# A change to a kernel

A Trainium2 kernel in raw Bass. Each change is traced through the code before it is run; then its result is given, and at the end why.

## The inputs

From the reference program:

~~~python
D_MODEL = 2048
BATCH = 1
SEQ = 256
DEPTH = 1
DEC_BATCH = 8
DEC_SEQ = 16
PAST_LEN = 256
CHUNK = 64
SWA_WIDTH = D_MODEL // 2
GLA_WIDTH = D_MODEL - SWA_WIDTH
SWA_HEAD_DIM = 64
SWA_HEADS = SWA_WIDTH // SWA_HEAD_DIM
SWA_KV_HEADS = max(1, SWA_HEADS // 8)
SWA_GROUP = SWA_HEADS // SWA_KV_HEADS
WINDOW = 128
WINDOW_CHUNKS = WINDOW // CHUNK
BAND = (WINDOW_CHUNKS + 1) * CHUNK
GLA_HEADS = 4
GLA_DV = GLA_WIDTH // GLA_HEADS
GLA_DK = GLA_DV // 2
GLA_GATE_RANK = 16
GLA_GATE_NORM = 16.0
GLA_BLOCK = 16
N_GROUPS = 4
EXPERTS_PER_GROUP = 8
N_EXPERTS = N_GROUPS * EXPERTS_PER_GROUP
TOP_K = 2
EXPERT_HIDDEN = D_MODEL // 4
MOE_BLOCK = 128
N_MOD = 6
EPS = 1e-6
NEG_INF = -1e30
IN_SIZES = (SWA_HEADS * SWA_HEAD_DIM, SWA_KV_HEADS * SWA_HEAD_DIM, SWA_KV_HEADS * SWA_HEAD_DIM,
            GLA_HEADS * GLA_DK, GLA_HEADS * GLA_DK, GLA_HEADS * GLA_DV, GLA_HEADS * GLA_DV,
            GLA_GATE_RANK)
D_IN = sum(IN_SIZES)
~~~

The reference program's inputs, by name, type and shape:

~~~text
x_prompt: float32 [1, 256, 2048]
x_sample: float32 [8, 16, 2048]
cache_swa_k: float32 [1, 8, 128, 2, 64]
cache_swa_v: float32 [1, 8, 128, 2, 64]
state_gla: float32 [1, 8, 4, 128, 256]
c_prompt: float32 [1, 2048]
c_sample: float32 [8, 2048]
g_mix_norm: float32 [1, 2048]
g_ffn_norm: float32 [1, 2048]
w_ada: float32 [1, 2048, 12288]
b_ada: float32 [1, 12288]
w_in: float32 [1, 2048, 4368]
attn_sinks: float32 [1, 16]
w_gla_gate: float32 [1, 16, 512]
b_gla_gate: float32 [1, 512]
g_gla_norm: float32 [1, 256]
w_out: float32 [1, 2048, 2048]
w_router_group: float32 [1, 2048, 4]
b_router_group: float32 [1, 4]
w_router_expert: float32 [1, 2048, 32]
b_router_expert: float32 [1, 32]
w_expert_gate: float32 [1, 32, 2048, 512]
w_expert_up: float32 [1, 32, 2048, 512]
w_expert_down: float32 [1, 32, 512, 2048]
g_final: float32 [2048]
~~~

## The kernel

This version passes the check below. Parts that the changes do not touch are left out, as marked.

~~~python
from contextlib import ExitStack
import concourse.bass as bass
from concourse import mybir
from concourse.alu_op_type import AluOpType as ALU
ACT = mybir.ActivationFunctionType
AX = mybir.AxisListType
F32 = mybir.dt.float32
I32 = mybir.dt.int32
U32 = mybir.dt.uint32
P = 128
D = 2048
KC = D // P
NT = 3
TOK = NT * P
NMOD = 6
DEC_B, DEC_T = 8, 16
WIN, CHUNK, HD = 128, 64, 64
SWA_H, SWA_KV = 16, 2
DK, DV, GH, GB = 128, 256, 4, 16
NE, GRP, EPG = 32, 4, 8
HID = 512
W = 64
NOVER = 2 * TOK // W
QN = 512
EPS = 1e-6
BIG = 4096.0
NEG = -1e30
COL_KV, COL_QB, COL_VB, COL_AB = 1024, 1280, 2304, 4352
PRE = 8
RING = 12
U_ADA0 = 0
U_KVA = 2 * KC
U_T = U_KVA + 3
U_V = U_T + 48
U_OUT = U_V + 48
U_MOE = U_OUT + 16
UE = 12
def wait_count(eng, sem, n):
    if not isinstance(n, int) or n > 0:
        eng.wait_ge(sem, n)
def peeled(eng, body, times, chain=None, per=0):
    body(0)
    if chain:
        chain.loop_from_one(per)
    with eng.Fori(1, times) as i:
        if chain:
            chain.enter(i, per)
        body(i)
        if chain:
            chain.leave(times)
class Chain:
    def __init__(self, eng, sem):
        self.eng, self.sem, self.n, self.extra, self.at = eng, sem, 0, 0, 0
    def __call__(self, ins):
        ins.then_inc(self.sem, 1)
        self.n += 1
        self.eng.wait_ge(self.sem, self.extra + self.n)
    def count(self, ins):
        ins.then_inc(self.sem, 1)
        self.n += 1
    def wait(self):
        self.eng.wait_ge(self.sem, self.extra + self.n)
    def loop_from_one(self, per):
        self.n -= per
    def enter(self, i, per):
        self.at, self.per, self.extra = self.n, per, i * per
    def leave(self, times):
        assert self.n - self.at == self.per, (self.n - self.at, self.per)
        self.n, self.extra = self.at + times * self.per, 0
def encoder_step(nc, A, O, stop_at=99):
    with ExitStack() as ctx:
        def sb(name, shape, dt=F32):
            return ctx.enter_context(nc.sbuf_tensor(name, shape, dt))
        def sem(name):
            return ctx.enter_context(nc.semaphore(name))
        ring = sb("ring", [P, RING * D])
        xbuf = sb("xbuf", [P, NT * D])
        hbuf = sb("hbuf", [P, KC * TOK])
        zbuf = sb("zbuf", [P, 16 * TOK])
        dbuf = sb("dbuf", [P, 2 * D])
        kva = sb("kva", [P, NT, 256])
        modr = sb("modr", [P, NMOD, QN])
        low = sb("low", [P, 1024])
        abT = low[:, 0:TOK]
        wgate = low[:, 512:1024]
        gheadb = sb("gheadb", [P, DV])
# ... lines 87 to 98 left out
        rs = sb("rs", [P, 3, 4])
        rt = low[:, 0:NT * 256].rearrange("p (t c) -> p t c", t=NT)
        gtab = sb("gtab", [P, NE + 1])
        stab = sb("stab", [P, NE])
        dest_i = sb("dest_i", [P, 2 * NT], I32)
        tok_i = sb("tok_i", [P, 2 * NT], I32)
        gate = sb("gate", [P, 2, NT])
        ov_f = hbuf[0:1, 4096:5120]
        ov_i = sb("ov_i", [1, 64], I32)
        cur = sb("cur", [P, 8, 1], I32)
        gcur, scur, ocur_i = cur[:, 0:2, :], cur[:, 2:4, :], cur[:, 4, :]
        ocur = stat[:, 56:60].unsqueeze(2)
        bank = [ctx.enter_context(nc.psum_tensor(f"bank{i}", [P, QN], F32)) for i in range(8)]
        h2_dram = nc.dram_tensor("h2_rows", (2 * TOK, D // 2), F32, kind="Internal").ap()
        y_dram = nc.dram_tensor("y_rows", (4 * TOK, D // 2), F32, kind="Internal").ap()
        slots_dram = nc.dram_tensor("slot_table", (NE * TOK + P, 1), I32, kind="Internal").ap()
        def unit(s):
            return ring[:, s * D:(s + 1) * D]
# ... lines 117 to 142 left out
        PT = dbuf[:, 3072:4096].rearrange("p (u n) -> p u n", u=2)
# ... lines 144 to 149 left out
        AT = arena[:, 4096:4608]
# ... lines 151 to 156 left out
        kflat = kva[:, :, :].rearrange("p t c -> p (t c)")
        wr = kflat[:, 0:576].rearrange("p (k c) -> p k c", k=KC)
        br = kflat[:, 576:612]
        tab_a = hbuf[:, 5120:5152].bitcast(I32)
        tab_f = hbuf[:, 5152:5248].rearrange("p (q e) -> p q e", q=3)
        gbc = dbuf[:, :].rearrange("p (q c) -> p q c", q=2)
        mul_tmp = zbuf[:, 0:1536].rearrange("p (u c) -> p u c", u=NT)
        h2 = [zbuf[:, 2048:4096], zbuf[:, 4096:6144]]
        sq_tmp = zbuf[:, 2048:6144]
        x1_parts = stat[:, 8:20].rearrange("p (t b) -> p t b", t=NT)
        xg = [zbuf[:, 1024 * u:1024 * u + 1024] for u in range(2)]
        xeT = [zbuf[:, 2048 + 1024 * u:3072 + 1024 * u].rearrange("p (c q s) -> p c q s", c=8, q=2)
               for u in range(2)]
        ysb = [zbuf[:, 4096 + 1024 * u:5120 + 1024 * u] for u in range(2)]
        sg = [hbuf[:, 256 * u:256 * u + 256] for u in range(2)]
        hid = [hbuf[:, 512 + 256 * u:768 + 256 * u] for u in range(2)]
        hidT = [hbuf[:, 1024 + 256 * u:1280 + 256 * u].rearrange("p (c q s) -> p c q s", c=2, q=2)
                for u in range(2)]
        gfin = hbuf[:, 2048:4096]
        yk = [ring[:, 4096 * t:4096 * t + 4096].rearrange("p (k d) -> p k d", k=2) for t in range(NT)]
        sqf = ring[:, 12288:14336]
        loaded = [sem(f"loaded{s}") for s in range(RING)]
        unit_used = sem("unit_used")
        x_in, c_in, small_in, cache_in, bias_in = (sem(n) for n in ("x_in", "c_in", "small_in", "cache_in", "bias_in"))
        ident_ready, gate_zero, consts = sem("ident_ready"), sem("gate_zero"), sem("consts")
        c_exp, cT_ps, cT_sb = sem("c_exp"), sem("cT_ps"), sem("cT_sb")
        xsq, xn, xT_ps, xT_sb = sem("xsq"), sem("xn"), sem("xT_ps"), sem("xT_sb")
        mods, modT_ps, modT_sb = sem("mods"), sem("modT_ps"), sem("modT_sb")
        h_prompt, h_sample = sem("h_prompt"), sem("h_sample")
        ev_a, ev_v = sem("ev_a"), sem("ev_v")
        kv_out, vnew_in = sem("kv_out"), sem("vnew_in")
        kdup_sb, kT_ps, kT_sb = sem("kdup_sb"), sem("kT_ps"), sem("kT_sb")
        sc_ps, sc_sb, nm_sb, p_exp, p_sb = sem("sc_ps"), sem("sc_sb"), sem("nm_sb"), sem("p_exp"), sem("p_sb")
        pT_ps, pT_sb, o_ps, o_sb = sem("pT_ps"), sem("pT_sb"), sem("o_ps"), sem("o_sb")
        lg_ps, lg_abs, lg_ln, lg_sb = sem("lg_ps"), sem("lg_abs"), sem("lg_ln"), sem("lg_sb")
        cum_ps, cum_exp, qk_sb, a_ps, a_sb = sem("cum_ps"), sem("cum_exp"), sem("qk_sb"), sem("a_ps"), sem("a_sb")
        s_in = [sem("s_in0"), sem("s_in1")]
        s_st = [sem("s_st0"), sem("s_st1")]
        kv_ps, s_new, inter, sp_out = sem("kv_ps"), sem("s_new"), sem("inter"), sem("sp_out")
        osq, r_exp, og_sb, ogT_ps, ogT_sb = sem("osq"), sem("r_exp"), sem("og_sb"), sem("ogT_ps"), sem("ogT_sb")
        gbc_ps, gbc_sb = sem("gbc_ps"), sem("gbc_sb")
        x_in2, x1, x1sq, x1sum = sem("x_in2"), sem("x1"), sem("x1sq"), sem("x1sum")
        bc_ps, h2_v = sem("bc_ps"), sem("h2_v")
        h2_out = [sem("h2_out0"), sem("h2_out1"), sem("h2_out2")]
        h2T_ps, h2T_sb, logit_ps = sem("h2T_ps"), sem("h2T_sb"), sem("logit_ps")
        g_exp, rank_rdy, rank_ps, dest_rdy = sem("g_exp"), sem("rank_rdy"), sem("rank_ps"), sem("dest_rdy")
        slots_init, slots_set, slots_in, tabs = sem("slots_init"), sem("slots_set"), sem("slots_in"), sem("tabs")
        ov_rdy, xg_zero, gfin_in = sem("ov_rdy"), sem("xg_zero"), sem("gfin_in")
        gat = [sem("gat0"), sem("gat1")]
        sct = [sem("sct0"), sem("sct1")]
        eT_ps, eT_v, eT_a = sem("eT_ps"), sem("eT_v"), sem("eT_a")
        gu_ps, gu_exp, hid_sb, hT_ps, hT_sb = sem("gu_ps"), sem("gu_exp"), sem("hid_sb"), sem("hT_ps"), sem("hT_sb")
        y_v, y_a, moe_done, y_gated = sem("y_v"), sem("y_a"), sem("moe_done"), sem("y_gated")
        yk_in = [sem("yk_in0"), sem("yk_in1"), sem("yk_in2")]
        fin_rs, fin_mul = sem("fin_rs"), sem("fin_mul")
        fin_sum, fin_sq, fin_rdy, fin_out = sem("fin_sum"), sem("fin_sq"), sem("fin_rdy"), sem("fin_out")
        rlog, rstd = sem("rlog"), sem("rstd")
        ocur_rdy = sem("ocur_rdy")
        ocur_in, router_in = sem("ocur_in"), sem("router_in")
        ch_v, ch_a, ch_p, ch_r = sem("ch_v"), sem("ch_a"), sem("ch_p"), sem("ch_r")
        w_ada, w_in, w_out = A["w_ada"][0], A["w_in"][0], A["w_out"][0]
        ada_v = w_ada.rearrange("(k p) (m c) -> p k m c", p=P, m=NMOD)
        in_v = w_in.rearrange("(k p) c -> p k c", p=P)
        out_v = w_out.rearrange("(k p) c -> p k c", p=P)
        eg_v = A["w_expert_gate"][0].rearrange("e (k p) f -> p e k f", p=P)
        eu_v = A["w_expert_up"][0].rearrange("e (k p) f -> p e k f", p=P)
        ed_v = A["w_expert_down"][0].rearrange("e (k p) d -> p e k d", p=P)
        st_v = A["state_gla"][0].rearrange("b h k v -> b k h v")
        so_v = O["gla_state_sample"][0].rearrange("b h k v -> b k h v")
        yout = [O["y_prompt"][0, 0:P, :], O["y_prompt"][0, P:2 * P, :],
                O["y_sample"].rearrange("b t d -> (b t) d")]
        y_rows = y_dram.rearrange("(k t p g) c -> t p k (g c)", k=2, t=NT, g=2)
        h2_rows = h2_dram.rearrange("(t p g) c -> t p (g c)", t=NT, g=2)
        H2_STEPS = [(q, t, q) for q in range(4) for t in range(2)] + [(4 + q, 2, q) for q in range(4)]
        LOGIT_BANK = (2, 5, 2)
        GATE_BANKS = ((3, 4, 6, 7), (0, 1, 6, 7))
        def steps_done(n):
            return 2 * n if n <= 4 else 4 + n
        def kv_bank(i, h):
            return (2, 0)[i % 2] + h // 2
        def loads_before(s):
            return len(range(s, U_MOE, PRE)) if s < PRE else 0
        block = ctx.enter_context(nc.Block())
        @block.sync
        def _(sp):
            sp.dma_start(crow[0:1, :], A["c_prompt"]).then_inc(c_in, 16)
            sp.dma_start(crow[1:9, :], A["c_sample"]).then_inc(c_in, 16)
            for t in range(2):
                sp.dma_start(x[:, t, :], A["x_prompt"][0, t * P:(t + 1) * P, :]).then_inc(x_in, 16)
            sp.dma_start(x[:, 2, :], A["x_sample"].rearrange("b t d -> (b t) d")).then_inc(x_in, 16)
            def fetch(n, src, dst=None, shift=0):
                if n >= PRE:
                    sp.wait_ge(unit_used, n - PRE + 1 + shift)
                dst = unit(n % PRE) if dst is None else dst
                sp.dma_start(dst, src).then_inc(loaded[n % PRE], 16)
            def quad(s):
                return unit(s).rearrange("p (k c) -> p k c", k=4)
# ... lines 254 to 262 left out
            for first, col, step in ((U_T, 0, COL_QB), (U_V, COL_VB, 2 * QN)):
                with sp.Fori(0, 2) as a:
                    n = first
                    for b in range(2):
# ... lines 267 to 270 left out
                        for k in range(8 * b, 8 * b + 8):
                            fetch(n, ada_v[:, k, bass.ds(a + (2 if first == U_T else 4), 1), :]
                                  .rearrange("p m c -> p (m c)"), None, 24 * a)
                            n += 1
            with sp.Fori(0, 2) as a:
# ... lines 276 to 325 left out
        def _(pool):
# ... lines 327 to 375 left out
            g.iota(iota_e[:, :], [[1, NE]], base=0, channel_multiplier=0, allow_small_or_imprecise_dtypes=True)
            g.iota(token[:, :, :], [[TOK, 2], [P, NT]], base=0, channel_multiplier=1, allow_small_or_imprecise_dtypes=True)
            link(g.iota(tok_i[:, :], [[TOK, 2], [P, NT]], base=0, channel_multiplier=1))
            link(g.memset(half[0:64, :], 0.0))
            link(g.memset(half[64:128, :], 1.0))
# ... lines 381 to 385 left out
            for q in range(4):
                g.dma_start(bias[32 * q:32 * q + 32, :, :], bv[q:q + 1].broadcast_to([32, NMOD, QN])).then_inc(bias_in, 16)
                g.dma_start(grow[32 * q:32 * q + 32, 0:1, :], gm[q:q + 1].broadcast_to([32, 1, QN])).then_inc(bias_in, 16)
                g.dma_start(grow[32 * q:32 * q + 32, 1:2, :], gf[q:q + 1].broadcast_to([32, 1, QN])).then_inc(bias_in, 16)
            pool.wait_ge(gate_zero, 1)
            for q in range(4):
                g.dma_start(wgate[32 * q:32 * q + 16, :], A["w_gla_gate"][0]).then_inc(small_in, 16)
            g.dma_start(wgate[16:17, :], A["b_gla_gate"]).then_inc(small_in, 16)
            g.dma_start(gheadb[:, :], A["g_gla_norm"].broadcast_to([P, DV])).then_inc(small_in, 16)
            g.dma_start(sinkb[:, :], A["attn_sinks"].broadcast_to([P, SWA_H])).then_inc(small_in, 16)
            sk = A["attn_sinks"].rearrange("a (j h u) -> u h a j", j=SWA_KV, u=2)
            for u in range(2):
                for h in range(4):
                    r = 64 * u + 16 * h
                    g.dma_start(sinks_s[r:r + 16, :], sk[u, h].broadcast_to([16, SWA_KV]),
                                allow_slow_non_contiguous=True).then_inc(small_in, 16)
            ck = A["cache_swa_k"][0].rearrange("b w j c -> w b j c")
# ... lines 403 to 421 left out
            g.dma_start(wr[:, :, GRP:], A["w_router_expert"][0].rearrange("(k p) c -> p k c", p=P)).then_inc(router_in, 16)
            g.dma_start(br[:, 0:GRP], A["b_router_group"].broadcast_to([P, GRP])).then_inc(router_in, 16)
            g.dma_start(br[:, GRP:], A["b_router_expert"].broadcast_to([P, NE])).then_inc(router_in, 16)
            for b in range(DEC_B):
                u = b % 2
# ... lines 427 to 450 left out
            pool.wait_ge(slots_init, 16)
            pool.wait_ge(dest_rdy, 1)
            for c in range(2 * NT):
                g.indirect_dma_start(slots_dram, bass.IndirectOffsetOnAxis(dest_i[:, c:c + 1].bitcast(U32), 0),
                                     tok_i[:, c:c + 1], None).then_inc(slots_set, 16)
            pool.wait_ge(slots_set, 16 * 2 * NT)
            tv = slots_dram[0:NE * TOK].rearrange("(e s) a -> s (e a)", e=NE)
            for q in range(2):
                g.dma_start(tab_a[64 * q:64 * q + 64, :], tv[0:W, :], allow_slow_non_contiguous=True).then_inc(slots_in, 16)
            for t in range(NT):
                pool.wait_ge(h2_out[t], 16)
            pool.wait_ge(logit_ps, NT)
            g.dma_start(gfin, A["g_final"].unsqueeze(0).broadcast_to([P, D])).then_inc(gfin_in, 16)
            for u in range(2):
                link(g.memset(xg[u], 0.0))
            pool.wait_ge(tabs, 1)
            rows_max, pairs_max = pool.to_reg(2 * TOK - 1), pool.to_reg(4 * TOK - 1)
            def settle(c):
                link.count(g.tensor_tensor(stat[0:1, 60 + c:61 + c], stat[0:1, 62:63], stat[0:1, 62:63], ALU.add))
            def gather(idx, u):
                settle(0)
                g.indirect_dma_start(xg[u], None, h2_dram, bass.IndirectOffsetOnAxis(idx.bitcast(U32), 0),
                                     bounds_check=rows_max, oob_is_err=False).then_inc(gat[u], 16)
            def scatter(idx, u):
                settle(1)
                g.indirect_dma_start(y_dram, bass.IndirectOffsetOnAxis(idx.bitcast(U32), 0), ysb[u], None,
                                     bounds_check=pairs_max, oob_is_err=False).then_inc(sct[u], 16)
            link(g.memset(cur[:, :, :], 0))
            def column(out, tab, c):
                link(g.tensor_copy(out, tab[:, bass.ds(c, 1)]))
            column(gcur[:, 0, :], gtab, 0)
            gather(gcur[:, 0, :], 0)
            def expert_rows(i):
                for u in range(2):
                    wait_count(pool, eT_ps, 2 * i + u)
                    column(gcur[:, 1 - u, :], gtab, 2 * i + (u + 1))
                    gather(gcur[:, 1 - u, :], 1 - u)
                    pool.wait_ge(y_v, 2 * i + (u + 1))
                    pool.wait_ge(y_a, 2 * i + (u + 1))
                    column(scur[:, u, :], stab, 2 * i + u)
                    scatter(scur[:, u, :], u)
# ... lines 492 to 498 left out
            with pool.If(n_over > 0):
                with pool.Fori(0, n_over) as i:
                    link.enter(i, 2)
                    at = pool.value_load(ov_i[0:1, bass.ds(i + 1 + NOVER, 1)], min_val=0, max_val=NE * TOK)
                    for q in range(2):
                        g.dma_start(cur[64 * q:64 * q + 64, 4, :], slots_dram[bass.ds(at, W), :]).then_inc(ocur_in, 16)
# ... lines 505 to 525 left out
        def _(pe):
# ... lines 527 to 533 left out
            def x_T(n):
                t, q = n // 4, n % 4
                pe.wait_ge(xn, t + 1)
                if n >= 2:
                    pe.wait_ge(xT_sb, n - 1)
                for k in range(4):
                    last = tr(bank[6 + n % 2][:, k * P:(k + 1) * P], x[:, t, (4 * q + k) * P:(4 * q + k + 1) * P], ident[:, :])
                last.then_inc(xT_ps, 1)
            def landed(n, extra=0):
                pe.wait_ge(loaded[n % PRE], 16 * (n // PRE + 1) + extra)
            def ada(b, n, k, extra=0):
                landed(n, extra)
                for q in range(4):
                    last = mm(bank[b][32 * q:32 * q + 32, :], cT[:, k, :], unit(n % PRE)[:, q * QN:(q + 1) * QN],
                              start=(k == 0), stop=(k == KC - 1))
                last.then_inc(unit_used, 1)
# ... lines 550 to 562 left out
            def h_chunk(k):
                pe.wait_ge(h_prompt, k + 1)
                pe.wait_ge(h_sample, 2 * (k // 4) + 2)
# ... lines 566 to 694 left out
            def gate_logits(t):
                mm(bank[2][:, :], abT[:, t * P:(t + 1) * P], wgate, start=True, stop=True).then_inc(lg_ps, 1)
            def cumulated(t):
                pe.wait_ge(lg_sb, t + 1)
                if t:
                    pe.wait_ge(s_new, 8 * t)
                for h in range(GH):
                    mm(bank[1][:, h * P:(h + 1) * P], lg[:, h * P:(h + 1) * P], tri_les[:, :], start=True, stop=True)
                mm(bank[2][:, :], tri_gts[:, :], lg, start=True, stop=True)
                for h in range(GH):
                    last = tr(bank[3][:, h * P:(h + 1) * P], zT[:, 12 + h, t * P:(t + 1) * P], ident[:, :])
                last.then_inc(cum_ps, 1)
            gate_logits(0)
            cumulated(0)
            for t in range(NT):
# ... lines 710 to 720 left out
                def outer(i):
                    q = slice(32 * (i // 2), 32 * (i // 2) + 32)
                    for h in range(GH):
                        last = mm(bank[kv_bank(i, h)][:, (h % 2) * DV:(h % 2 + 1) * DV], kk[q, i % 2, h * P:(h + 1) * P],
                                  vr[q, 0, t, h * DV:(h + 1) * DV], start=True, stop=True)
                    last.then_inc(kv_ps, 1)
                outer(0)
                for i in range(8):
                    B = 8 * t + i
# ... lines 730 to 735 left out
                    if t < 2:
                        S = Sp[B % 2]
                    else:
                        pe.wait_ge(s_in[u], 16 * (i // 2 + 1))
                        S = Sin[u]
# ... lines 741 to 752 left out
            def spread(m, banks, before):
                for kind in range(2):
                    for q in range(4):
                        if kind:
                            pe.wait_ge(gbc_sb, before + q + 1)
                        r = slice(32 * q, 32 * q + 32)
                        mm(bank[banks[q]][:, :], sel[r, kind, :], modr[r, m, :], start=True, stop=True).then_inc(gbc_ps, 1)
# ... lines 760 to 780 left out
            def spread_norm(n):
                if n == 0:
                    pe.wait_ge(gbc_sb, 8)
                if n == 1:
                    pe.wait_ge(x1, 5)
                if n >= 2:
                    pe.wait_ge(h2_v, steps_done(n - 1))
                r = slice(32 * (n % 4), 32 * (n % 4) + 32)
                b = 6 - 3 * (n % 2)
                mm(bank[b][:, :], sel[r, n // 4, :], modr[r, 4, :], start=True, stop=True)
                mm(bank[b + 1][:, :], sel[r, n // 4, :], modr[r, 3, :], start=True, stop=True).then_inc(bc_ps, 1)
            def logits(t):
                pe.wait_ge(h2T_sb, 8 if t < 2 else 12)
                if t == 2:
                    pe.wait_ge(rank_rdy, 1)
                for k in range(KC):
                    last = mm(bank[LOGIT_BANK[t]][:, 64 * t:64 * t + GRP + NE], hT[:, k, t * P:(t + 1) * P], wr[:, k, :],
                              start=(k == 0), stop=(k == KC - 1))
                last.then_inc(logit_ps, 1)
# ... lines 800 to 815 left out
            logits(2)
            pe.wait_ge(rank_rdy, NT)
            for t in range(NT):
                for b in range(t + 1):
                    mm(bank[5][:, t * NE:(t + 1) * NE], (tri_lt if b == t else ones)[:, :], rt[:, b, 96:128],
                       start=(b == 0), stop=(b == t))
            for b in range(NT):
                last = mm(bank[5][:, 3 * NE:4 * NE], ones[:, :], rt[:, b, 96:128], start=(b == 0), stop=(b == NT - 1))
            last.then_inc(rank_ps, 1)
            pe.wait_ge(h2_v, 12)
            spread(5, GATE_BANKS[1], 8)
            pe.wait_ge(dest_rdy, 1)
            pe.wait_ge(ov_rdy, 1)
            pe.wait_ge(gbc_sb, 16)
            def rows_T(u, e, gat_need):
                pe.wait_ge(gat[u], gat_need)
                for c in range(8):
                    last = tr(bank[c // 4][:, (c % 4) * P:(c % 4 + 1) * P], xg[u][:, c * P:(c + 1) * P], ident[:, :])
                last.then_inc(eT_ps, 1)
            def expert_landed(j, e):
                pe.wait_ge(loaded[j], 16 * loads_before(j) + 16 + e * 16)
# ... lines 837 to 849 left out
            def hidden_T(u, e):
                pe.wait_ge(hid_sb, e + 1)
                for c in range(2):
                    last = tr(bank[4][:, c * P:(c + 1) * P], hid[u][:, c * P:(c + 1) * P], ident[:, :])
                last.then_inc(hT_ps, 1)
            def down(u, e):
                pe.wait_ge(hT_sb, e + 1)
                wait_count(pe, y_v, e)
                wait_count(pe, y_a, e)
                for k in range(4):
                    expert_landed(8 + k, e)
                    for n in range(2):
                        for q in range(2):
                            last = mm(bank[5 + n][64 * q:64 * q + 64, :], hidT[u][:, k % 2, k // 2, :],
                                      unit(8 + k)[:, 1024 * q + QN * n:1024 * q + QN * n + QN],
                                      start=(k == 0), stop=(k == 3))
                    last.then_inc(unit_used, 1)
            rows_T(0, 0, 16)
            def two_experts(i):
                for u in range(2):
                    e = 2 * i + u
                    up(u, e, e + 1)
                    rows_T(1 - u, e + 1, 16 * i + 16 * (1 + u))
                    hidden_T(u, e)
                    down(u, e)
# ... lines 875 to 886 left out
        def _(act):
# ... lines 888 to 890 left out
            def inv_rms(sq, n_done, cols, out, n):
                act.wait_ge(sq, n_done)
                af(rs[:, 0, out], stat[:, cols], ACT.Ln, scale=1.0 / n, bias=stat[:, 45:46]).then_inc(rlog, 1)
                rcount[0] += 1
                act.wait_ge(rlog, rcount[0])
                af(rs[:, 0, out], rs[:, 0, out], ACT.Exp, scale=-0.5).then_inc(rstd, 1)
# ... lines 897 to 918 left out
            with act.Fori(0, 2) as a:
                for b in range(2):
                    act.wait_ge(unit_used, 24 * a + (U_T + 12 * b + 4))
                    for c in range(2):
                        last = cp(zT[:, bass.ds(8 * a + (4 * b + c), 1), :].rearrange("p a n -> p (a n)"), bank[c][:, 0:TOK])
                    last.then_inc(ev_a, 1)
            vflat = xbuf[:, :].rearrange("p (a c) -> p a c", a=2)
# ... lines 926 to 971 left out
            def log1p_exp(t):
                act.wait_ge(lg_abs, t + 1)
                link(af(lg, lg, ACT.Exp, scale=-1.0))
                af(lg, lg, ACT.Ln, bias=1.0).then_inc(lg_ln, 1)
            def cum_exps(t):
                act.wait_ge(cum_ps, t + 1)
                af(ebT, bank[1][:, :], ACT.Exp)
                af(enbT, bank[1][:, :], ACT.Exp, scale=-1.0)
                af(esuf, bank[2][:, :], ACT.Exp).then_inc(cum_exp, 1)
                if t:
                    act.wait_ge(og_sb, t)
                af(silu_r, vr[:, 1, t, :], ACT.Exp, scale=-1.0).then_inc(r_exp, 1)
            log1p_exp(0)
            cum_exps(0)
            for t in range(NT):
                act.wait_ge(inter, 8 * t + 8)
                for h in range(GH):
                    last = af(ogsq[:, (h % 2) * DV:(h % 2 + 1) * DV], bank[4 + h][:, 0:DV], ACT.Square, accum_out=stat[:, 48 + h:49 + h])
                    if h % 2 and h < 3:
                        link(last)
                last.then_inc(osq, 1)
                if t + 1 < NT:
                    log1p_exp(t + 1)
                inv_rms(osq, t + 1, slice(48, 52), slice(0, 4), DV)
                if t + 1 < NT:
                    cum_exps(t + 1)
                for q in range(2):
                    act.wait_ge(ogT_ps, 2 * t + q + 1)
                    cp(hT[:, 8 + 4 * q:12 + 4 * q, t * P:(t + 1) * P], bank[4 + q][:, :].rearrange("p (k c) -> p k c", k=4)).then_inc(ogT_sb, 1)
            act.wait_ge(s_st[0], 64)
            act.wait_ge(s_st[1], 64)
            for n in range(8):
                act.wait_ge(gbc_ps, n + 1)
                cp(gbc[:, n // 4, (n % 4) * QN:(n % 4 + 1) * QN], bank[GATE_BANKS[0][n % 4]][:, :]).then_inc(gbc_sb, 1)
            if stop_at < 4:
                return
            for b in range(4):
                act.wait_ge(x1, b + 2)
                for t in range(NT):
                    n = NT * b + t
                    if n >= 8:
                        act.wait_ge(x1sq, n - 7)
                    af(sq_tmp[:, QN * (n % 8):QN * (n % 8) + QN], x[:, t, QN * b:QN * b + QN], ACT.Square,
                       accum_out=x1_parts[:, t, b:b + 1]).then_inc(x1sq, 1)
            inv_rms(x1sum, 1, slice(0, NT), slice(0, NT), D)
            for s, (_, t, q) in enumerate(H2_STEPS):
                act.wait_ge(h2T_ps, s + 1)
                cp(hT[:, 4 * q:4 * q + 4, t * P:(t + 1) * P], bank[s % 2][:, :].rearrange("p (k c) -> p k c", k=4)).then_inc(h2T_sb, 1)
            for t in range(NT):
                act.wait_ge(g_exp, 2 * t + 1)
                af(rt[:, t, 128:134], rt[:, t, 128:134], ACT.Exp).then_inc(g_exp, 1)
            for n in range(8):
                act.wait_ge(gbc_ps, 8 + n + 1)
                cp(gbc[:, n // 4, (n % 4) * QN:(n % 4 + 1) * QN], bank[GATE_BANKS[1][n % 4]][:, :]).then_inc(gbc_sb, 1)
            def rows_copy(u, n):
                act.wait_ge(eT_ps, n + 1)
                cp(xeT[u][:, 4:8, :, :].rearrange("p c q s -> p (c q s)"), bank[1][:, :]).then_inc(eT_a, 1)
            def exp_gate(u, e):
                act.wait_ge(gu_ps_need(e)[0], gu_ps_need(e)[1])
                af(sg[u], bank[2 + u][:, 0:256], ACT.Exp, scale=-1.0).then_inc(gu_exp, 1)
            def gu_ps_need(e):
                return unit_used, U_MOE + 8 + e * UE
            def y_copy(u, e, sct_need):
                act.wait_ge(hT_ps, e + 1)
                cp(hidT[u].rearrange("p c q s -> p (c q s)"), bank[4][:, 0:256]).then_inc(hT_sb, 1)
                act.wait_ge(unit_used, U_MOE + UE + e * UE)
                wait_count(act, sct[u], sct_need)
                cp(ysb[u][:, QN:2 * QN], bank[6][:, :]).then_inc(y_a, 1)
            for t in range(NT):
                act.wait_ge(h2_out[t], 16)
            rows_copy(0, 0)
            def two_experts(i):
                for u in range(2):
                    e = 2 * i + u
                    exp_gate(u, e)
                    rows_copy(1 - u, e + 1)
                    y_copy(u, e, 16 * i)
            peeled(act, two_experts, NE // 2)
            act.wait_ge(ov_rdy, 1)
            n_over = act.value_load(ov_i[0:1, 0:1], min_val=0, max_val=NOVER)
            with act.If(n_over > 0):
                with act.Fori(0, n_over) as i:
                    rows_copy(0, i + NE + 1)
                    exp_gate(0, i + NE)
                    y_copy(0, i + NE, 16 * 16 + 16 * i)
            with act.Else():
                act.nop()
            act.wait_ge(moe_done, 1)
            for t in range(NT):
                nc.scalar.dma_start(yk[t], y_rows[t]).then_inc(yk_in[t], 16)
            def gated(t):
                act.wait_ge(yk_in[t], 16)
                af(yk[t][:, 0, :], yk[t][:, 0, :], ACT.Copy, scale=gate[:, 0, t:t + 1]).then_inc(y_gated, 1)
            gated(0)
            gated(1)
# ... lines 1067 to 1078 left out
        def _(dve):
            link = Chain(dve, ch_v)
            v = nc.vector
            ts, tt, stt, cp = v.tensor_scalar, v.tensor_tensor, v.scalar_tensor_tensor, v.tensor_copy
            link(v.memset(cT, 0.0))
            v.memset(abT, 1.0)
            v.memset(wgate, 0.0).then_inc(gate_zero, 1)
            def refine(done, cols, out, n):
                y, m, w = (rs[:, q, out] for q in range(3))
                dve.wait_ge(rstd, done)
                link_(ts(m, stat[:, cols], 1.0 / n, EPS, ALU.mult, ALU.add))
                link_(tt(w, y, y, ALU.mult))
                link_(tt(w, w, m, ALU.mult))
                link_(ts(w, w, -0.5, 1.5, ALU.mult, ALU.add))
                link_(tt(y, y, w, ALU.mult))
            link_ = Chain(dve, ch_r)
            dve.wait_ge(c_exp, 1)
            link(ts(ctmp, ctmp, 1.0, None, ALU.add))
            link(v.reciprocal(ctmp, ctmp))
            tt(cT[:, :, 0:9], bank[5][:, 0:9 * KC].rearrange("p (k r) -> p k r", k=KC), ctmp, ALU.mult).then_inc(cT_sb, 1)
            refine(1, slice(0, NT), slice(0, NT), D)
            for t in range(NT):
                ts(x[:, t, :], x[:, t, :], rs[:, 0, t:t + 1], None, ALU.mult).then_inc(xn, 1)
            dve.wait_ge(consts, 1)
            dve.wait_ge(bias_in, 16 * 12)
# ... lines 1104 to 1107 left out
            dve.wait_ge(mods, 2)
            stt(modr[:, 1, :], modr[:, 1, :], 1.0, grow[:, 0, :], ALU.add, ALU.mult).then_inc(mods, 1)
            for m in range(2):
                dve.wait_ge(modT_ps, m + 1)
# ... lines 1112 to 1115 left out
            for q in range(4):
                hs = hT[:, 4 * q:4 * q + 4, 256:384].rearrange("p k (b n) -> p k b n", b=DEC_B)
                for m, op in ((1, ALU.mult), (0, ALU.add)):
                    c = modT[:, m, 4 * q:4 * q + 4, 1:9].unsqueeze(3).broadcast_to([P, 4, DEC_B, DEC_T])
                    tt(hs, hs, c, op).then_inc(h_sample, 1)
                    if m == 1:
# ... lines 1122 to 1124 left out
            for q in range(4):
                last = cp(abT[32 * q:32 * q + 16, :], bank[3][32 * q:32 * q + 16, 0:TOK])
            last.then_inc(ev_v, 1)
            def mod_out(m_first, a, first):
                dve.wait_ge(unit_used, 24 * a + (first + 24))
                m = bass.ds(a + m_first, 1)
                tt(modr[:, m, :].rearrange("p m c -> p (m c)"), bank[4][:, :],
                   bias[:, m, :].rearrange("p m c -> p (m c)"), ALU.add).then_inc(mods, 1)
            with dve.Fori(0, 2) as a:
                for b in range(2):
                    dve.wait_ge(unit_used, 24 * a + (U_T + 12 * b + 4))
                    for c in range(2, 4):
                        last = cp(zT[:, bass.ds(8 * a + (4 * b + c), 1), :].rearrange("p a n -> p (a n)"), bank[c][:, 0:TOK])
                    last.then_inc(ev_v, 1)
                mod_out(2, a, U_T)
# ... lines 1140 to 1145 left out
            dve.wait_ge(mods, NMOD + 1)
            stt(modr[:, 4, :], modr[:, 4, :], 1.0, grow[:, 1, :], ALU.add, ALU.mult).then_inc(mods, 1)
            if stop_at < 2:
                return
# ... lines 1150 to 1159 left out
            for j in range(SWA_KV):
                last = cp(kT2[:, j, :], bank[j][:, 0:TOK])
            dve.wait_ge(ch_a, 1)
            link(last)
            cp(stat[:, 42:43], stat[:, 0:1]).then_inc(kT_sb, 1)
            dve.wait_ge(small_in, 16 * 15)
            def soft_a(s):
# ... lines 1167 to 1170 left out
                if s < 16:
# ... lines 1172 to 1174 left out
                    for u in range(2):
                        last = stt(sS[s % 3][:, u * n:(u + 1) * n], bank[2 * (s % 2) + u][:, 0:n], HD ** -0.5,
                                   band[:, 256 - n:256], ALU.mult, ALU.add)
                else:
                    n = 144
                    sink = sinks_s[:, :]
                    for u in range(2):
                        r = slice(64 * u, 64 * u + 64)
                        last = ts(sS[s % 3][r, 0:2 * n], bank[2 * (s % 2) + u][r, 0:2 * n], HD ** -0.5, None, ALU.mult)
                last.then_inc(sc_sb, 1)
                dve.wait_ge(sc_sb, s + 1)
                link(v.tensor_reduce(st[:, 6:8], sS[s % 3][:, 0:2 * n].rearrange("p (u n) -> p u n", u=2), AX.X, ALU.max))
                link(tt(st[:, 6:8], st[:, 6:8], sink, ALU.max))
                link(ts(st[:, 0:2], st[:, 6:8], -1.0, None, ALU.mult))
                tt(st[:, 2:4], st[:, 0:2], sink, ALU.add).then_inc(nm_sb, 1)
            def soft_b(s):
                st = stat[:, 8 + 8 * (s % 2):16 + 8 * (s % 2)]
                n = (P * (s // 8 + 1)) if s < 16 else 144
                dve.wait_ge(p_exp, s + 1)
                link(tt(st[:, 4:6], st[:, 4:6], st[:, 2:4], ALU.add))
                link(v.reciprocal(st[:, 4:6], st[:, 4:6]))
                for u in range(2):
                    p = sS[s % 3][:, u * n:(u + 1) * n]
                    last = ts(p, p, st[:, 4 + u:5 + u], None, ALU.mult)
                last.then_inc(p_sb, 1)
            for s in range(25):
# ... lines 1201 to 1208 left out
            def gate_abs(t):
                dve.wait_ge(lg_ps, t + 1)
                link(cp(AT, bank[2][:, :]))
                stt(lg, AT, -1.0, AT, ALU.mult, ALU.max).then_inc(lg_abs, 1)
            def log_sigmoid(t):
                dve.wait_ge(lg_ln, t + 1)
                stt(lg, AT, 0.0, lg, ALU.min, ALU.subtract).then_inc(lg_sb, 1)
            gate_abs(0)
            log_sigmoid(0)
            for t in range(NT):
                cols = slice(t * P, (t + 1) * P)
                dve.wait_ge(cum_exp, t + 1)
                for u in range(2):
                    stt(kk[:, u, :], bank[3][:, :], par_col[:, u:u + 1], esuf, ALU.mult, ALU.mult)
                q3 = zT[:, 8:12, cols]
                k3 = zT[:, 12:16, cols]
                e3 = ebT.rearrange("p (h n) -> p h n", h=GH)
                tt(k3, k3, enbT.rearrange("p (h n) -> p h n", h=GH), ALU.mult)
                link(stt(q3, q3, DK ** -0.5, e3, ALU.mult, ALU.mult))
                for u in range(2):
                    tt(qdm[:, u, :, :], q3, par_row[:, u:u + 1, :].broadcast_to([P, GH, P]), ALU.mult)
                cp(dec[:, :, 8 * t:8 * t + 8], ebT.rearrange("p (h b n) -> p h b n", h=GH, b=8)[:, :, :, 15]).then_inc(qk_sb, 1)
                dve.wait_ge(a_ps, t + 1)
                tt(AT.rearrange("p (h n) -> p h n", h=GH), bank[0][:, :].rearrange("p (h n) -> p h n", h=GH),
                   tri_le[:, :].unsqueeze(1).broadcast_to([P, GH, P]), ALU.mult).then_inc(a_sb, 1)
                for i in range(8):
                    B = 8 * t + i
# ... lines 1236 to 1248 left out
                    for h in range(GH):
                        c = slice(h * DV, (h + 1) * DV)
                        last = stt(new[:, c], S[:, c], dec[:, h, B:B + 1], bank[kv_bank(i, h)][:, (h % 2) * DV:(h % 2 + 1) * DV],
                                   ALU.mult, ALU.add)
                    last.then_inc(s_new, 1)
                    if i == 0:
                        dve.wait_ge(r_exp, t + 1)
                        link(ts(silu_r, silu_r, 1.0, None, ALU.add))
                    elif i < 5:
                        c = slice((i - 1) * DV, i * DV)
                        link(v.reciprocal(silu_r[:, c], silu_r[:, c]))
                    elif i == 5:
                        link(tt(silu_r, silu_r, vr[:, 1, t, :], ALU.mult))
                    elif i == 6:
                        r4 = silu_r.rearrange("p (h n) -> p h n", h=GH)
                        link(tt(r4, r4, gheadb[:, :].unsqueeze(1).broadcast_to([P, GH, DV]), ALU.mult))
                if t + 1 < NT:
                    gate_abs(t + 1)
# ... lines 1267 to 1271 left out
                for h in range(GH):
                    c = slice(h * DV, (h + 1) * DV)
                    last = stt(og[:, c], bank[4 + h][:, 0:DV], rs[:, 0, h:h + 1], silu_r[:, c], ALU.mult, ALU.mult)
                last.then_inc(og_sb, 1)
            dve.wait_ge(gbc_sb, 8)
# ... lines 1277 to 1285 left out
                        xs = x[:, t, bass.ds(1024 * a + QN * b, QN)]
                        link(tt(mul_tmp[:, t, :], bank[3 * b + t][:, :], g_, ALU.mult))
                        last = tt(xs, xs, mul_tmp[:, t, :], ALU.add)
                    last.then_inc(x1, 1)
                link.leave(2)
            if stop_at < 4:
                return
            dve.wait_ge(x1sq, 4 * NT)
            v.tensor_reduce(stat[:, 0:NT], x1_parts, AX.X, ALU.add).then_inc(x1sum, 1)
            refine(5, slice(0, NT), slice(0, NT), D)
            for s, (n, t, q) in enumerate(H2_STEPS):
                if s == 8:
                    dve.wait_ge(h2_out[0], 16)
                    dve.wait_ge(h2T_ps, 7)
                c = slice(q * QN, (q + 1) * QN)
                b = 6 - 3 * (n % 2)
                dve.wait_ge(bc_ps, n + 1)
                link(stt(h2[t % 2][:, c], x[:, t, c], rs[:, 0, t:t + 1], bank[b][:, :], ALU.mult, ALU.mult))
                tt(h2[t % 2][:, c], h2[t % 2][:, c], bank[b + 1][:, :], ALU.add).then_inc(h2_v, 1)
            dve.wait_ge(router_in, 64)
            for t in range(NT):
                R = rt[:, t, :]
                dve.wait_ge(logit_ps, t + 1)
                v.memset(R[:, 4:8], -3e38)
                tt(R[:, 0:4], bank[LOGIT_BANK[t]][:, 64 * t:64 * t + 4], br[:, 0:4], ALU.add)
                link(tt(R[:, 8:40], bank[LOGIT_BANK[t]][:, 64 * t + 4:64 * t + 36], br[:, 4:36], ALU.add))
                link(v.max(R[:, 40:48], R[:, 0:8]))
                link(v.max_index(R[:, 48:56].bitcast(U32), R[:, 40:48], R[:, 0:8]))
                link(cp(R[:, 56:57], R[:, 48:49].bitcast(U32)))
                link(ts(R[:, 60:64], iota_e[:, 0:4], R[:, 56:57], None, ALU.is_equal))
                link(ts(R[:, 64:72], R[:, 8:16], R[:, 60:61], None, ALU.mult))
                for q in range(1, 4):
                    link(stt(R[:, 64:72], R[:, 8 + 8 * q:16 + 8 * q], R[:, 60 + q:61 + q], R[:, 64:72], ALU.mult, ALU.add))
                link(v.max(R[:, 72:80], R[:, 64:72]))
                link(v.max_index(R[:, 80:88].bitcast(U32), R[:, 72:80], R[:, 64:72]))
                link(cp(R[:, 88:90], R[:, 80:82].bitcast(U32)))
                link(ts(R[:, 92:93], R[:, 56:57], float(EPG), None, ALU.mult))
                link(ts(R[:, 88:90], R[:, 88:90], R[:, 92:93], None, ALU.add))
                tt(R[:, 132:133], R[:, 73:74], R[:, 72:73], ALU.subtract)
                v.memset(R[:, 133:134], 0.0)
                link(ts(R[:, 128:132], R[:, 0:4], R[:, 40:41], None, ALU.subtract))
                for q in range(2):
                    last = ts(R[:, 160 + 32 * q:192 + 32 * q], iota_e[:, :], R[:, 88 + q:89 + q], None, ALU.is_equal)
                link(last)
                tt(R[:, 96:128], R[:, 160:192], R[:, 192:224], ALU.add).then_inc(rank_rdy, 1)
                v.memset(R[:, 134:136], 0.0).then_inc(g_exp, 1)
                dve.wait_ge(g_exp, 2 * t + 2)
                link(v.tensor_reduce(R[:, 136:137], R[:, 128:132], AX.X, ALU.add))
                link(ts(R[:, 137:138], R[:, 132:133], 1.0, None, ALU.add))
                link(tt(R[:, 136:137], R[:, 136:137], R[:, 137:138], ALU.mult))
                link(v.reciprocal(gate[:, 0, t:t + 1], R[:, 136:137]))
                link(tt(gate[:, 1, t:t + 1], gate[:, 0, t:t + 1], R[:, 132:133], ALU.mult))
            dve.wait_ge(rank_ps, 1)
            for t in range(NT):
                R = rt[:, t, :]
                for q in range(2):
                    link(tt(R[:, 224:256], R[:, 160 + 32 * q:192 + 32 * q], bank[5][:, t * NE:(t + 1) * NE], ALU.mult))
                    link(v.tensor_reduce(R[:, 140 + q:141 + q], R[:, 224:256], AX.X, ALU.add))
                    link(stt(R[:, 142 + q:143 + q], R[:, 88 + q:89 + q], float(TOK), R[:, 140 + q:141 + q], ALU.mult, ALU.add))
                    link(cp(dest_i[:, NT * q + t:NT * q + t + 1], R[:, 142 + q:143 + q]))
            cp(stat[:, 43:44], stat[:, 0:1]).then_inc(dest_rdy, 1)
            cnt = bank[5][0:1, 3 * NE:4 * NE]
            ex, cum, tmp = ov_f[:, 0:32], ov_f[:, 32:64], ov_f[:, 64:96]
            link(v.memset(ex, 0.0))
            for w in range(1, TOK // W):
                link(stt(ex, cnt, float(w * W), ex, ALU.is_gt, ALU.add))
            link(cp(cum, ex))
            for sft in (1, 2, 4, 8, 16):
                link(cp(tmp, cum))
                link(tt(cum[:, sft:32], cum[:, sft:32], tmp[:, 0:32 - sft], ALU.add))
            le = ov_f[:, 128:128 + NOVER * 32].rearrange("p (i e) -> p i e", i=NOVER)
            idx = ov_f[:, 96:96 + NOVER]
            c3 = cum.unsqueeze(1).broadcast_to([1, NOVER, NE])
            i3 = iota_e[0:1, 0:NOVER].unsqueeze(2).broadcast_to([1, NOVER, NE])
            link(tt(le, c3, i3, ALU.is_le))
            res = ov_f[:, 960:1020]
            link(v.tensor_reduce(idx, le, AX.X, ALU.add))
            link(ts(res[:, 1:1 + NOVER], idx, float(NE - 1), None, ALU.min))
            link(tt(le, le, ex.unsqueeze(1).broadcast_to([1, NOVER, NE]), ALU.mult))
            link(v.tensor_reduce(res[:, 1 + NOVER:1 + 2 * NOVER], le, AX.X, ALU.add))
            o = res[:, 1 + NOVER:1 + 2 * NOVER]
            link(tt(o, iota_e[0:1, 0:NOVER], o, ALU.subtract))
            link(ts(o, o, 1.0, float(W), ALU.add, ALU.mult))
            link(stt(o, res[:, 1:1 + NOVER], float(TOK), o, ALU.mult, ALU.add))
            link(cp(res[:, 0:1], cum[:, 31:32]))
            link(cp(ov_i[:, 0:1 + 2 * NOVER], res[:, 0:1 + 2 * NOVER]))
            cp(ov_i[:, 60:61], ov_i[:, 0:1]).then_inc(ov_rdy, 1)
            dve.wait_ge(slots_in, 32)
            f0, f1, f2 = (tab_f[:, q, :] for q in range(3))
            link(cp(f0, tab_a[:, :]))
            link(ts(f1, f0, float(TOK), -float(TOK), ALU.is_ge, ALU.mult))
            link(tt(f1, f1, f0, ALU.add))
            link(ts(f1, f1, 2.0, half[:, 0:1], ALU.mult, ALU.add))
            link(ts(f2, f0, 2.0, half[:, 0:1], ALU.mult, ALU.add))
            cp(gtab[:, 0:NE], f1)
            cp(gtab[:, NE:NE + 1], f1[:, NE - 1:NE])
            link(cp(stab[:, :], f2))
            cp(stat[:, 44:45], stat[:, 0:1]).then_inc(tabs, 1)
            def rows_copy(u, n):
                dve.wait_ge(eT_ps, n + 1)
                cp(xeT[u][:, 0:4, :, :].rearrange("p c q s -> p (c q s)"), bank[0][:, :]).then_inc(eT_v, 1)
            def hidden(u, e):
                dve.wait_ge(gu_exp, e + 1)
                link(ts(sg[u], sg[u], 1.0, None, ALU.add))
                link(v.reciprocal(sg[u], sg[u]))
                link(tt(sg[u], sg[u], bank[2 + u][:, 0:256], ALU.mult))
                tt(hid[u], sg[u], bank[2 + u][:, 256:512], ALU.mult).then_inc(hid_sb, 1)
            def y_copy(u, e, sct_need):
                dve.wait_ge(unit_used, U_MOE + UE + e * UE)
                wait_count(dve, sct[u], sct_need)
                cp(ysb[u][:, 0:QN], bank[5][:, :]).then_inc(y_v, 1)
            rows_copy(0, 0)
            def two_experts(i):
                for u in range(2):
                    e = 2 * i + u
                    hidden(u, e)
                    rows_copy(1 - u, e + 1)
                    y_copy(u, e, 16 * i)
            peeled(dve, two_experts, NE // 2, link, 6)
            n_over = dve.value_load(ov_i[0:1, 0:1], min_val=0, max_val=NOVER)
            with dve.If(n_over > 0):
                with dve.Fori(0, n_over) as i:
# ... lines 1408 to 1410 left out
                    link(cp(a0, ocur_i))
                    link(ts(m0, a0, float(TOK), -float(TOK), ALU.is_ge, ALU.mult))
                    link(tt(m0, m0, a0, ALU.add))
                    link(ts(m0, m0, 2.0, half[:, 0:1], ALU.mult, ALU.add))
                    link(ts(a0, a0, 2.0, half[:, 0:1], ALU.mult, ALU.add))
                    cp(gcur[:, 0, :], m0)
                    cp(scur[:, 0, :], a0).then_inc(ocur_rdy, 1)
# ... lines 1418 to 1425 left out
            def normed(t):
                refine(t + 6, slice(t, t + 1), slice(t, t + 1), D)
                if t < 2:
                    dve.nop().then_inc(fin_rs, 1)
                    return
                stt(x[:, t, :], x[:, t, :], rs[:, 0, t:t + 1], gfin, ALU.mult, ALU.mult).then_inc(fin_rdy, 1)
            for t in range(NT):
                y0, y1 = yk[t][:, 0, :], yk[t][:, 1, :]
                dve.wait_ge(y_gated, t + 1)
                fin(stt(y0, y1, gate[:, 1, t:t + 1], y0, ALU.mult, ALU.add))
                fin(tt(y0, y0, gbc[:, t // 2, :], ALU.mult))
                tt(x[:, t, :], x[:, t, :], y0, ALU.add).then_inc(fin_sum, 1)
# ... lines 1438 to 1440 left out
_INS = ["x_prompt", "x_sample", "cache_swa_k", "cache_swa_v", "state_gla", "c_prompt", "c_sample", "g_mix_norm",
# ... lines 1442 to 1444 left out
_OUTS = [("y_prompt", (1, 256, 2048)), ("y_sample", (8, 16, 2048)), ("swa_k_prompt", (1, 1, 128, 2, 64)),
# ... lines 1446 to 1448 left out
def kernel(**inputs):
# ... lines 1450 to 1455 left out
    for name in _INS:
        a = _np.ascontiguousarray(inputs[name])
        arrays[f"in_{name}"] = a
        ins[name] = nc.dram_tensor(f"in_{name}", a.shape, _mybir.dt.from_np(a.dtype), kind="ExternalInput").ap()
    for name, shape in _OUTS:
        outs[name] = nc.dram_tensor(f"out_{name}", shape, _mybir.dt.float32, kind="ExternalOutput").ap()
# ... lines 1462 to 1465 left out
~~~

## The check

Each version is built for the chip and then run in the instruction-level simulator with its race detector on. The run must end, and the outputs must be finite and agree with the reference within bounds. A version can fail by a data race, a semaphore race, a deadlock, NaN or inf, wrong values, a read of memory that it has not written, or a refusal by the build. The simulator fills memory that was never written with NaN and refuses most reads of bytes that still belong to an earlier tile.

## Change 1, to the kernel above

~~~diff
--- before.py
+++ after.py
@@ -199,7 +199,7 @@
         bc_ps, h2_v = sem("bc_ps"), sem("h2_v")
         h2_out = [sem("h2_out0"), sem("h2_out1"), sem("h2_out2")]
         h2T_ps, h2T_sb, logit_ps = sem("h2T_ps"), sem("h2T_sb"), sem("logit_ps")
-        g_exp, rank_rdy, rank_ps, dest_rdy = sem("g_exp"), sem("rank_rdy"), sem("rank_ps"), sem("dest_rdy")
+        g_arg, g_exp, rank_rdy, rank_ps, dest_rdy = sem("g_arg"), sem("g_exp"), sem("rank_rdy"), sem("rank_ps"), sem("dest_rdy")
         slots_init, slots_set, slots_in, tabs = sem("slots_init"), sem("slots_set"), sem("slots_in"), sem("tabs")
         ov_rdy, xg_zero, gfin_in = sem("ov_rdy"), sem("xg_zero"), sem("gfin_in")
         gat = [sem("gat0"), sem("gat1")]
@@ -1018,7 +1018,7 @@
                 act.wait_ge(h2T_ps, s + 1)
                 cp(hT[:, 4 * q:4 * q + 4, t * P:(t + 1) * P], bank[s % 2][:, :].rearrange("p (k c) -> p k c", k=4)).then_inc(h2T_sb, 1)
             for t in range(NT):
-                act.wait_ge(g_exp, 2 * t + 1)
+                act.wait_ge(g_arg, t + 1)
                 af(rt[:, t, 128:134], rt[:, t, 128:134], ACT.Exp).then_inc(g_exp, 1)
             for n in range(8):
                 act.wait_ge(gbc_ps, 8 + n + 1)
@@ -1328,22 +1328,22 @@
                     last = ts(R[:, 160 + 32 * q:192 + 32 * q], iota_e[:, :], R[:, 88 + q:89 + q], None, ALU.is_equal)
                 link(last)
                 tt(R[:, 96:128], R[:, 160:192], R[:, 192:224], ALU.add).then_inc(rank_rdy, 1)
-                v.memset(R[:, 134:136], 0.0).then_inc(g_exp, 1)
-                dve.wait_ge(g_exp, 2 * t + 2)
-                link(v.tensor_reduce(R[:, 136:137], R[:, 128:132], AX.X, ALU.add))
-                link(ts(R[:, 137:138], R[:, 132:133], 1.0, None, ALU.add))
-                link(tt(R[:, 136:137], R[:, 136:137], R[:, 137:138], ALU.mult))
-                link(v.reciprocal(gate[:, 0, t:t + 1], R[:, 136:137]))
-                link(tt(gate[:, 1, t:t + 1], gate[:, 0, t:t + 1], R[:, 132:133], ALU.mult))
+                v.memset(R[:, 134:136], 0.0).then_inc(g_arg, 1)
             dve.wait_ge(rank_ps, 1)
-            for t in range(NT):
-                R = rt[:, t, :]
-                for q in range(2):
-                    link(tt(R[:, 224:256], R[:, 160 + 32 * q:192 + 32 * q], bank[5][:, t * NE:(t + 1) * NE], ALU.mult))
-                    link(v.tensor_reduce(R[:, 140 + q:141 + q], R[:, 224:256], AX.X, ALU.add))
-                    link(stt(R[:, 142 + q:143 + q], R[:, 88 + q:89 + q], float(TOK), R[:, 140 + q:141 + q], ALU.mult, ALU.add))
-                    link(cp(dest_i[:, NT * q + t:NT * q + t + 1], R[:, 142 + q:143 + q]))
+            picks = rt[:, :, 160:224].rearrange("p t (q e) -> p t q e", q=2)
+            ranks = bank[5][:, 0:NT * NE].rearrange("p (t e) -> p t e", t=NT).unsqueeze(2).broadcast_to([P, NT, 2, NE])
+            link(tt(picks, picks, ranks, ALU.mult))
+            link(v.tensor_reduce(rt[:, :, 140:142], picks, AX.X, ALU.add))
+            link(stt(rt[:, :, 142:144], rt[:, :, 88:90], float(TOK), rt[:, :, 140:142], ALU.mult, ALU.add))
+            link(cp(dest_i[:, :].rearrange("p (q t) -> p t q", q=2), rt[:, :, 142:144]))
             cp(stat[:, 43:44], stat[:, 0:1]).then_inc(dest_rdy, 1)
+            dve.wait_ge(g_exp, NT)
+            group_sum, pair_sum, second = rt[:, :, 136], rt[:, :, 137], rt[:, :, 132]
+            link(v.tensor_reduce(group_sum, rt[:, :, 128:132], AX.X, ALU.add))
+            link(ts(pair_sum, second, 1.0, None, ALU.add))
+            link(tt(group_sum, group_sum, pair_sum, ALU.mult))
+            link(v.reciprocal(gate[:, 0, :], group_sum))
+            link(tt(gate[:, 1, :], gate[:, 0, :], second, ALU.mult))
             cnt = bank[5][0:1, 3 * NE:4 * NE]
             ex, cum, tmp = ov_f[:, 0:32], ov_f[:, 32:64], ov_f[:, 64:96]
             link(v.memset(ex, 0.0))
~~~

### Trace

1. Hunks in order.
 - Semaphore list: `g_arg` is added beside `g_exp`.
 - ScalarE loop: `act.wait_ge(g_exp, 2 * t + 1)` becomes `act.wait_ge(g_arg, t + 1)`, guarding the Exp over `rt[:, t, 128:134]`.
 - VectorE router loop: the memset of `R[:, 134:136]` now increments `g_arg`; the per-tile `g_exp` wait and five gate operations leave the loop.
 - Rank block: the t, q loops become four batched instructions over `picks` (columns 160:224), `ranks` (bank 5, columns 0:96), columns 140:144 and `dest_i`.
 - Gate block: after `dest_rdy`, one wait `g_exp >= 3` and five batched operations on columns 128:138 and `gate`.

2. Semaphore space. The printed `sem(...)` calls come to 130, with `loaded` counted as 12; the new total is 131. The Trainium skill gives 256 hardware semaphores per NeuronCore, of which some are reserved, so the budget likely holds, perhaps with wide room.

3. Semaphore values. `g_arg` starts at 0 and only the VectorE memset raises it: 1, 2, 3 for t = 0, 1, 2. ScalarE waits for 1, 2, 3. `g_exp` is now raised only by the ScalarE Exp: 1, 2, 3. VectorE waits for 3. Previously two engines raised `g_exp`; each semaphore now has a single producer in the printed lines, and 3 can only mean all three Exps. No ambiguous increment appears.

4. Are the Exp inputs complete when `g_arg` reaches t+1? Column 132 comes from `tt(R[:, 132:133], ...)`, column 133 from `v.memset(R[:, 133:134], 0.0)`, columns 128:132 from `link(ts(R[:, 128:132], ...))`. After them stand two linked waits and the 96:128 add, then the memset that increments. The skill describes VectorE's queue as strict FIFO, and its DRAIN holds the next operation until the pipeline empties; the linked wait after the 128:132 write follows both unlinked writes. The incrementing instruction sits in the same place as before, so the guarantee at the cross-engine edge is unchanged. For t = 1 the same instructions address columns 384:390 of `low`, for t = 2 columns 640:646.

5. Can the engines block each other? VectorE for t = 0 needs `logit_ps` 1, and PE's `logits(0)` needs `h2T_sb` 8. ScalarE raises `h2T_sb` to 12 before it enters the Exp loop. `logits(2)` needs `rank_rdy` 1, raised in VectorE's trip 0, which no longer waits for ScalarE. After trip 2 `rank_rdy` is 3 and `g_arg` is 3. PE then runs the rank matmuls and raises `rank_ps`; VectorE passes. ScalarE runs its three Exps without needing `rank_ps`, so `g_exp` reaches 3. PE's `spread(5, ...)` needs `gbc_sb`, which ScalarE raises after the Exps. `dest_rdy` and `ov_rdy` follow on VectorE. No cycle.

6. Does running trips 1 and 2 without the `g_exp` wait let VectorE overwrite what ScalarE still uses? Trip t+1 writes only row t+1 of `rt`, 256 columns further on. The batched rank block writes 160:224, 140:142 and 142:144 of every row while ScalarE may still be writing 128:134. These are disjoint bytes inside interleaved strides. If overlap were judged by outer extent it would look shared, so a comparable access matters: ScalarE's copy into `hT[:, 4 * q:4 * q + 4, 256:384]` (t = 2) can run beside `logits(0)` reading `hT[:, k, 0:128]`, ordered only by `h2T_sb` 8, and its strided extent encloses some of those reads. Interleaved disjoint accesses of this sort already occur; the byte sets here do not intersect.

7. The product. `picks` is [128, 3, 2, 32] with element steps 256, 32, 1; `ranks` is [128, 3, 2, 32] with steps 32, 0, 1. Is a three-free-dimension `tensor_tensor` legal? The printed `tt(hs, hs, c, op)` uses [P, 4, 8, 16] with a broadcast that prevents merging, so it too needs three free dimensions, and the skill names three 3-D patterns for this instruction. One input is PSUM and one SBUF, which meets the skill's limit of one PSUM tensor input. Output equals the first input exactly, element by element, so no shifted overlap arises.

8. Does the in-place product destroy something needed? The one-hots in 160:224 feed the 96:128 sum, which finished before `rank_rdy`. PE reads only 96:128. The later printed lines use 140:144, 88:90 and the gate columns. The old scratch 224:256 is simply unused. The new write is safe.

9. Reduce and address. `tensor_reduce` over X maps [128, 3, 2, 32] to [128, 3, 2] at 140:142, matching the old `140 + q`. Then `rt[:, :, 88:90] * 384 + rt[:, :, 140:142]` goes to 142:144. `dest_i` viewed as `p t q` has steps 1 and 3, so element (t, q) lands at column 3q + t: (0,0) to 0, (1,1) to 4, (2,1) to 5. That equals `NT * q + t`. All four are linked, so each read has its wait, and `dest_rdy` follows them.

10. Bank 5. VectorE reads tile 1's logits there before raising `rank_rdy` 2; PE writes ranks only after 3. VectorE then reads after `rank_ps`. PE's spread uses banks 0, 1, 6, 7, and `down` reaches bank 5 only after PE has passed `dest_rdy` and `ov_rdy`; the `cnt` reads precede `ov_rdy`. No collision of bank and quadrant results.

11. The moved gate block. `dve.wait_ge(g_exp, NT)` covers all Exp writes. `group_sum` [128, 3] reduces [128, 3, 4]; `pair_sum` is 1 plus the exponential in column 132; their product is inverted into `gate[:, 0, :]`, and `gate[:, 1, :]` multiplies by `second`. Shapes are [128, 3] throughout, and the formula is the old one. Column 137 is written before it is read.

12. Are the gates ready for readers? ScalarE's `gated` comes after its `act.wait_ge(ov_rdy, 1)`, and VectorE raises `ov_rdy` after the linked gate writes. VectorE's own later reads follow those waits too.

13. Does the earlier `dest_rdy` let Pool touch `hbuf` too soon? `dest_rdy` follows `rank_ps`, which follows `logits(2)` on PE, itself after `h2T_sb` 12; so the `hT` writes and reads are over before `tab_a` is filled. `ov_f` on VectorE has the same chain, plus `g_exp` 3.

14. Chain counts: `Chain` counts each call as issued; the two-expert loop still has six links, matching `per` 6. The skipped lines of the expert parts are left out and are not judged.

15. Weighing: no fault emerged. The riskiest new access is the in-place batched product over `picks` with the broadcast PSUM `ranks`; `dve.wait_ge(rank_ps, 1)` closes its order. The remaining doubt is how the builder takes the new strided shapes. The forecast is a pass.

Verdict before the run: it passes the check (chance of passing: 92 in 100).

### Result

The version passed the check.

## Why change 1 passed

A near version failed with a semaphore race:

~~~text
SemaphoreRace: DVE (I-5672) increments semaphore 185:g_exp from 4 to 5 and is not ordered after Activation (I-4244)'s wait for it >= 3, which can be met by Activation (I-4242) (incremented it to 2) and also by this update: on hardware the wait may pass after either.
~~~

From that version to this one:

~~~diff
--- before.py
+++ after.py
@@ -200,5 +200,5 @@
         h2_out = [sem("h2_out0"), sem("h2_out1"), sem("h2_out2")]
         h2T_ps, h2T_sb, logit_ps = sem("h2T_ps"), sem("h2T_sb"), sem("logit_ps")
-        g_exp, rank_rdy, rank_ps, dest_rdy = sem("g_exp"), sem("rank_rdy"), sem("rank_ps"), sem("dest_rdy")
+        g_arg, g_exp, rank_rdy, rank_ps, dest_rdy = sem("g_arg"), sem("g_exp"), sem("rank_rdy"), sem("rank_ps"), sem("dest_rdy")
         slots_init, slots_set, slots_in, tabs = sem("slots_init"), sem("slots_set"), sem("slots_in"), sem("tabs")
         ov_rdy, xg_zero, gfin_in = sem("ov_rdy"), sem("xg_zero"), sem("gfin_in")
@@ -1019,5 +1019,5 @@
                 cp(hT[:, 4 * q:4 * q + 4, t * P:(t + 1) * P], bank[s % 2][:, :].rearrange("p (k c) -> p k c", k=4)).then_inc(h2T_sb, 1)
             for t in range(NT):
-                act.wait_ge(g_exp, 2 * t + 1)
+                act.wait_ge(g_arg, t + 1)
                 af(rt[:, t, 128:134], rt[:, t, 128:134], ACT.Exp).then_inc(g_exp, 1)
             for n in range(8):
@@ -1329,5 +1329,5 @@
                 link(last)
                 tt(R[:, 96:128], R[:, 160:192], R[:, 192:224], ALU.add).then_inc(rank_rdy, 1)
-                v.memset(R[:, 134:136], 0.0).then_inc(g_exp, 1)
+                v.memset(R[:, 134:136], 0.0).then_inc(g_arg, 1)
             dve.wait_ge(rank_ps, 1)
             picks = rt[:, :, 160:224].rearrange("p t (q e) -> p t q e", q=2)
@@ -1338,5 +1338,5 @@
             link(cp(dest_i[:, :].rearrange("p (q t) -> p t q", q=2), rt[:, :, 142:144]))
             cp(stat[:, 43:44], stat[:, 0:1]).then_inc(dest_rdy, 1)
-            dve.wait_ge(g_exp, 2 * NT)
+            dve.wait_ge(g_exp, NT)
             group_sum, pair_sum, second = rt[:, :, 136], rt[:, :, 137], rt[:, :, 132]
             link(v.tensor_reduce(group_sum, rt[:, :, 128:132], AX.X, ALU.add))
~~~

The change removes `dve.wait_ge(g_exp, 2 * t + 2)` from the router loop, so VectorE may run ahead through all three tiles. In the passing kernel VectorE and ScalarE both raised `g_exp`; that per-tile wait made them alternate, so each count had one possible origin.

The near version dropped the alternation but kept the shared semaphore: ScalarE still waited on `2 * t + 1`. The message gives the case: I-5672, a VectorE increment from 4 to 5, is unordered after I-4244's wait for `>= 3`, which either ScalarE's I-4242 or this update can help meet. It is not ordered after I-4242's increment either, which would also have made it safe. I-5672 is likely the t = 2 memset and I-4244 the t = 1 Exp.

This version splits the counter. `v.memset(R[:, 134:136], 0.0).then_inc(g_arg, 1)` is the only increment of `g_arg`, and `act.wait_ge(g_arg, t + 1)` its only wait. `g_exp` is raised only by the Exps, to 3, which `dve.wait_ge(g_exp, NT)` needs in full.

By count the near version's ambiguity looks harmless (not run on a chip): at I-4244 ScalarE has added at most 1, so 3 already implies two memsets.

The batched operations hold too: `dve.wait_ge(rank_ps, 1)` orders bank 5, and columns 140:144 and 160:224 miss the Exp's 128:134.

The trace in hindsight. Step 3 decided it: one producer per semaphore, `g_arg` 1 to 3 and `g_exp` 1 to 3, which is what separates this version from the near one.

Step 4 is false in "its DRAIN holds the next operation until the pipeline empties": the Trainium skill adds that an operation that is not held starts earlier, and that DRAIN is no data-visibility fence. The order rests on the linked waits and the increment on the later memset.

Step 2's totals, 130 and 131, recount correctly. Its "wide room" goes unshown: `g_exp`, 86th in printed order, carries id 185, so consecutive ids would end at 230.

The pass settles, for the build and simulator, the doubts of steps 6, 7 and 15 about interleaved strides and new shapes. Steps 5, 6 and 13 lean partly on left-out calls and the unprinted `hT` binding.

To carry over. When a change removes a wait that made two engines alternate on one shared semaphore, check that every remaining wait on it can be met by only one set of increments, or that each direction has its own semaphore.
